# A change to a kernel

A Trainium2 kernel in raw Bass. Each change is traced through the code before it is run; then its result is given, and at the end why.

## The inputs

From the reference program:

~~~python
D_MODEL = 1024
BATCH = 1
SEQ = 512
DEPTH = 1
MIX_WIDTH = D_MODEL
DIFF_WIDTH = MIX_WIDTH // 2
RET_WIDTH = MIX_WIDTH - DIFF_WIDTH
N_DIFF_HEADS = 4
DIFF_V_DIM = DIFF_WIDTH // N_DIFF_HEADS
DIFF_QK_DIM = DIFF_V_DIM // 2
N_RET_HEADS = 4
RET_V_DIM = RET_WIDTH // N_RET_HEADS
RET_QK_DIM = RET_V_DIM // 2
DIFF_QK_COLS = N_DIFF_HEADS * 2 * DIFF_QK_DIM
RET_QK_COLS = N_RET_HEADS * RET_QK_DIM
SPLIT_SIZES = (DIFF_QK_COLS, DIFF_QK_COLS, DIFF_WIDTH, RET_QK_COLS, RET_QK_COLS, RET_WIDTH, RET_WIDTH)
SPLIT_POINTS = (512, 1024, 1536, 1792, 2048, 2560)
IN_COLS = 3072
ROPE_THETA = 500000.0
ROPE_FRACTION = 4
RET_THETA = 10000.0
Q_BLOCK = 128
RET_CHUNK = 128
N_KEYS = 128
N_EXPERTS = N_KEYS * N_KEYS
PEER_HEADS = 8
PEER_TOPK = 16
PEER_KEY_DIM = 256
PEER_TOKEN_BLOCK = 128
EPS = 1e-6
CONV_W = D_MODEL
CONV_K = 3
M_HEADS = 8
M_V = D_MODEL
M_DV = M_V // M_HEADS
M_DK = M_DV // 2
M_QK = M_HEADS * M_DK
QK_CONV_K = 4
CHUNK = 64
P_HEADS = 8
P_TOPK = 16
P_DQ = 256
def setup_inputs(seed=0):
    out = dict(first_inputs(seed))
    for name, value in second_inputs(seed + 1).items():
        if name != "x":
            out[name + "_2"] = value
    return out
def setup_inputs(seed=0):
    import zlib
    import numpy as np
    out = dict(_drawn_inputs(seed))
    spreads = {}
    factors = {'diff_lambda': 3.338,
     'norm1_pre_2': 3.222,
     'norm1_post_2': 4.41,
     'b_igate_2': 64.0,
     'mh_norm_w_2': 6.051,
     'norm2_post_2': 8.0}
    for name, (base, spread) in spreads.items():
        noise = np.random.default_rng([zlib.crc32(name.encode()), seed]).standard_normal(out[name].shape)
        drawn = base * np.exp(spread * noise) if base else spread * noise
        out[name] = __import__('jax').numpy.asarray(drawn.astype(out[name].dtype))
    for name, factor in factors.items():
        out[name] = (out[name] * factor).astype(out[name].dtype)
    return out
~~~

## The kernel

This version passes the check below. Parts that the changes do not touch are left out, as marked.

~~~python
from contextlib import ExitStack
import numpy as np
import concourse.bass as bass
from concourse import mybir
F32 = mybir.dt.float32
BF16 = mybir.dt.bfloat16
U32 = mybir.dt.uint32
ALU = mybir.AluOpType
ACT = mybir.ActivationFunctionType
AX = mybir.AxisListType.X
P = 128
D = 1024
T = 512
TB = T // P
DC = D // P
EPS = 1e-6
H = 4
QK = 64
LAMBDA_INIT = 0.2
MH = 8
# ... lines 21 to 23 left out
K = 16
SLOTS = PH * K
PAIR = 2
SLAB = DC * 512
HALF = SLAB // 2
GB = 2
RING = 6
GROUP = RING // 2
# ... lines 32 to 37 left out
BODY = 4
CK = 32
CHUNKS = NK // CK
STEPS = CK // BODY
TG = 8
# ... lines 43 to 55 left out
N_IN1, N_OUT1, N_WQ, N_Z, N_ADA, N_CONV, N_QK, N_V, N_O, N_BR, N_OUT2 = 6, 2, 4, CK // 4, 12, 6, 2, 2, 2, 8, 2
N_EXP = TILES // 2 - N_Z
LATE = CK - 4 * ROUNDS
PICKED = PH - 1
S_IN1 = 0
S_ADA = S_IN1 + N_IN1
# ... lines 62 to 67 left out
S_O2 = S_V2 + N_V
S_BR = S_O2 + N_O
# ... lines 70 to 80 left out
def tile_job(t):
    pair = t // 2
    return 2 * (3 * pair + 2 if pair < PH // 2 else PH + pair) + t % 2
class Count:
    def __init__(self, eng, sem):
        self.eng, self.sem, self.n = eng, sem, 0
    def inc(self, ins):
        self.n = self.n + 1
        return ins.then_inc(self.sem, 1)
    def wait(self):
        self.eng.wait_ge(self.sem, self.n)
def build(nc, d, out):
    with ExitStack() as ctx:
# ... lines 94 to 97 left out
        def sem(name):
            return ctx.enter_context(nc.semaphore(name))
        x_res = sb("x_res", [P, TB, D])
        xn = sb("xn", [P, TB, D])
        hT = sb("hT", [P, DC, T])
        wring = sb("wring", [P, PAIR, SLAB])
        NRING, NSPREAD = RING * 2 * D, 2 * DT * CK
        ring = sb("ring", [P, NRING + NSPREAD])
# ... lines 106 to 116 left out
        paired2 = hot2.rearrange("p k (t u) n -> p k t (u n)", u=2).rearrange("p k t (n u) -> p k t n u", u=2)
        iotab = sb("iotab", [P, NK], BF16)
        silz = sb("silz", [P, DC, N_ADA - 1 + QUAD])
        fold = sb("fold", [P, N_ADA])
        idx = sb("idx", [P, 2, RING], U32)
        dots = sb("dots", [P, RING])
        gelu = sb("gelu", [P, RING])
        coef = sb("coef", [P, RING])
        proj = ps("proj", [P, 4, 512])
        tps = ps("tps", [P, 2, 512])
# ... lines 127 to 132 stand in the diff
        gathered = xn[:, GB:2 * GB, :]
        act_z = hT[:, 0:2, 0:DT]
        coef_t = hT[:, 2:4, 0:DT]
        first_coefs = hT[:, 0:4, 0:DT]
        first_z = part(ring, NRING + NSPREAD // 2, CK * DT).rearrange("p (i t) -> p i t", t=DT)
        hot1 = hT[:, 4:4 + PARTS, 0:TG * CK].bitcast(BF16).rearrange("p c (k t n u) -> p c k t n u", k=2, n=CK, u=2)
        onehot1 = hT[:, 7, 0:TG * CK].bitcast(BF16).rearrange("p (k t n u) -> p k t n u", k=2, n=CK, u=2)
        rest = hT[:, 7, 0:DT]
        iota = gate[:, 0:NK // GB, :].rearrange("p s b -> p (s b)")
        dqT = part(ring, 0, 2048).rearrange("p (c t) -> p c t", c=4)
# ... lines 143 to 147 left out
        NTOE = 2 * T - P
# ... lines 149 to 154 left out
        stg = xn[:, :, :].rearrange("p b n -> p (b n)").rearrange("p (s b n) -> p s b n", s=2, b=TB)
# ... lines 156 to 161 left out
        lamp = part(ring, 25600, 4 * QK)
# ... lines 163 to 172 left out
        LONG, SHORT = 4, 4
# ... lines 174 to 198 left out
        vaug = part(ring, 0, TB * MH * (P + 1)).rearrange("p (b h n) -> p b h n", b=TB, h=MH)
        yaT = part(ring, 4128, 4096).rearrange("p (c t) -> p c t", c=DC)
        qT2 = part(ring, 8224, 2048).rearrange("p (c t) -> p c t", c=4)
        kT2 = part(ring, 10272, 2048).rearrange("p (c t) -> p c t", c=4)
        mixT = part(ring, 8224, 4096).rearrange("p (c t) -> p c t", c=DC)
        ymT = part(ring, 0, 4096).rearrange("p (c t) -> p c t", c=DC)
        NPT = sum(T - P * s for s in range(TB))
        mP = part(ring, 12320, 2 * NPT).rearrange("p (k n) -> p k n", k=2)
        wts = part(ring, 12320 + 2 * NPT, 1024).rearrange("p (k n) -> p k n", k=2)
        convw = part(ring, NRING + NSPREAD - 64, 56)
        hm = part(work, 0, 4096).rearrange("p (b h n) -> p b h n", b=TB, h=MH)
        hmw = part(work, 0, 4096).rearrange("p (b n) -> p b n", b=TB)
        mrow = part(work, 4096, 2560).rearrange("p (k t) -> p k t", k=5)
        sel = part(work, 6656, MH * P).rearrange("p (h m) -> p h m", h=MH)
        cx = part(work, 0, 2 * 516).rearrange("p (k n) -> p k n", k=2)
# ... lines 214 to 219 stand in the diff
        wif = part(work, 7680, 128).rearrange("p (c n) -> p c n", c=DC)
        bif = stat[0:MH, 188:190]
        acol = part(stat, 100, 32).rearrange("p (b h) -> p b h", b=TB)
        ecol = part(stat, 132, 32).rearrange("p (b h) -> p b h", b=TB)
        ss = part(stat, 0, 4)
        rstd = part(stat, 4, 4)
        mx = part(stat, 8, 4).rearrange("p (k m) -> p k m", k=2)
        nmx = part(stat, 12, 4).rearrange("p (k m) -> p k m", k=2)
        psum = part(stat, 16, 4).rearrange("p (k m) -> p k m", k=2)
        pinv = part(stat, 20, 4).rearrange("p (k m) -> p k m", k=2)
# ... lines 230 to 233 left out
        st32 = part(stat, 36, 32).rearrange("p (b h) -> p b h", b=TB)
# ... lines 235 to 243 left out
        in_x = [sem(f"in_x{tb}") for tb in range(TB)]
        in_cst, in_ident, in_g1, in_blk1 = sem("in_cst"), sem("in_ident"), sem("in_g1"), sem("in_blk1")
        sq_done, b_arg, z_ready = sem("sq_done"), sem("b_arg"), sem("z_ready")
        in_keys, in_bias, in_late, in_conv = sem("in_keys"), sem("in_bias"), sem("in_late"), sem("in_conv")
        in_lstm, in_mhg, in_post, stored = sem("in_lstm"), sem("in_mhg"), sem("in_post"), sem("stored")
        in_mod1, in_mod2, in_last, ada_stored = sem("in_mod1"), sem("in_mod2"), sem("in_last"), sem("ada_stored")
        slab = [sem(f"slab{q}") for q in range(2 * PAIR)]
        row = [sem(f"row{r}") for r in range(RING)]
        mm_done, mm_free = sem("mm_done"), sem("mm_free")
        tr_done, tr_free = sem("tr_done"), sem("tr_free")
        rms_done, xn_ready, x_ready = sem("rms_done"), sem("xn_ready"), sem("x_ready")
        rotated, lam_arg, lam_exp = sem("rotated"), sem("lam_arg"), sem("lam_exp")
        dec_arg, dec_done = sem("dec_arg"), sem("dec_done")
        sc_done, sc_max, sc_exp, a_ready = sem("sc_done"), sem("sc_max"), sem("sc_exp"), sem("a_ready")
        o_done, o_free, hn_arg, hn_done = sem("o_done"), sem("o_free"), sem("hn_arg"), sem("hn_done")
        rs_done, rp_ready, mix_ready, mix_a = sem("rs_done"), sem("rp_ready"), sem("mix_ready"), sem("mix_a")
        key_done, key_free = sem("key_done"), sem("key_free")
        g_arg, g_exp, eid_ready, idx_ready = sem("g_arg"), sem("g_exp"), sem("eid_ready"), sem("idx_ready")
        dot_done, gelu_done, coef_done = sem("dot_done"), sem("gelu_done"), sem("coef_done")
        choice_set, hot1_set, hot_ready = sem("choice_set"), sem("hot1_set"), sem("hot_ready")
        away_set, hot2_ready = sem("away_set"), sem("hot2_ready")
        spread_done, spread_free = sem("spread_done"), sem("spread_free")
        z_done, z_act, coef_t_ready = sem("z_done"), sem("z_act"), sem("coef_t_ready")
        slot_free, acc_done, acc_free = sem("slot_free"), sem("acc_done"), sem("acc_free")
        zeros_set, out_ready, paced = sem("zeros_set"), sem("out_ready"), sem("paced")
        c_silu, c_copied, qk_conv, qk_ready = sem("c_silu"), sem("c_copied"), sem("qk_conv"), sem("qk_ready")
        v_ones, if_done, if_act, ln_done = sem("v_ones"), sem("if_done"), sem("if_act"), sem("ln_done")
        rows_ready, cols_done, cols_ready, nm_done = sem("rows_ready"), sem("cols_done"), sem("cols_ready"), sem("nm_done")
# ... lines 272 to 277 stand in the diff
        ada_held, ada_done = sem("ada_held"), sem("ada_done")
        ada_dram = nc.dram_tensor("ada_rows", (1, 6 * D), F32).ap()
        def peer_sum(tb):
            return gathered[:, tb, :].rearrange("p (k n) -> p k n", k=2) if tb < GB else proj[:, 2 * (tb - GB):2 * (tb - GB) + 2, :]
        def in_pairs(t):
            return t.rearrange("p (t u) -> p t u", u=2)
        def halves_of(n):
            t = picked.rearrange("p l (q n) -> p (l q) n", n=2 * K)
            return t[:, :, 0:n], t[:, :, n:2 * n]
        def picks_of(h, m):
            t = picked.rearrange("p (b c) (q n) -> p b c q n", c=2, n=2 * K)[:, :, m, :, :]
            return (choice[:, :, m, h * K:(h + 1) * K].rearrange("p b (q u) -> p b q u", u=2), t[:, :, :, 0:2], t[:, :, :, 2:4])
        def out_row(tb):
            return hT[:, 2 * tb:2 * tb + 2, :]
# ... lines 292 to 302 left out
        TR_YM = TR_N2 + 8
        TR_F2 = TR_YM + 8
        TR_T2 = TR_F2 + 8
        @block.sync
        def _(sp):
            def quarter(q):
                return wring[:, q // 2, q % 2 * HALF:(q % 2 + 1) * HALF]
# ... lines 310 to 319 left out
            def reload(first, n, whole):
                with sp.Fori(0, n // PAIR) as it:
                    pair = it + first // PAIR
                    for q in range(2 * PAIR):
                        sp.wait_ge(mm_done, pair * 8 + (4 * (q // 2) + 4 if whole else 2 * q + 2))
                        sp.dma_start(quarter(q), d["slabs"][bass.ds(pair * 4 + (q + 4), 1)].rearrange("s p n -> (s p) n")).then_inc(slab[q], 16)
# ... lines 326 to 329 left out
            reload(S_V2, N_V + N_O, True)
            reload(S_BR, N_BR, False)
            sp.wait_ge(mm_done, 4 * S_WQ2)
# ... lines 333 to 340 left out
        def _(pool):
# ... lines 342 to 358 left out
            def pick(layer, h):
# ... lines 360 to 374 left out
                pool.tensor_tensor(a, a, b, ALU.add).then_inc(pick_last, 1)
# ... lines 376 to 385 left out
        def _(pe):
            def transposes(job, sources):
                if job >= 2:
                    pe.wait_ge(tr_free, job - 1)
                for k, s in enumerate(sources):
                    t = pe.transpose(tps[:, job % 2, k * P:(k + 1) * P], s, ident[:, :])
                t.then_inc(tr_done, 1)
# ... lines 393 to 399 left out
            def half_landed(q, pair):
                pe.wait_ge(slab[q], pair * 16 + 16)
            def bank_free(job):
                pe.wait_ge(mm_free, job + 1)
            def token_major(first, n, lhs):
                with pe.Fori(0, n // PAIR) as it:
                    pair = it + first // PAIR
                    for k in range(PAIR):
                        for tb in range(TB):
                            token_block(pair, k, tb, lhs, 4 * k + tb)
            def token_block(pair, k, tb, lhs, job):
                if tb == 0:
                    half_landed(2 * k, pair)
                bank_free(pair * 8 + job)
                for c in range(DC):
                    if tb == 0 and c == DC // 2:
                        half_landed(2 * k + 1, pair)
                    m = pe.matmul(proj[:, job % 4, :], lhs[:, c, tb * P:(tb + 1) * P],
                                  wring[:, k, c * 512:(c + 1) * 512], start=(c == 0), stop=(c == DC - 1))
                m.then_inc(mm_done, 1)
            def transposed_tile(k, j, rhs):
                for c in range(DC):
                    at = (j * DC + c) * P
                    m = pe.matmul(proj[:, j, :], wring[:, k, at:at + P], rhs[:, c, :],
                                  start=(c == 0), stop=(c == DC - 1))
                m.then_inc(mm_done, 1)
            def all_read(first):
                pe.wait_ge(mm_free, 4 * first + 4)
# ... lines 428 to 461 left out
            def modulation(rows):
                for n in rows:
                    pair, k = divmod(S_ADA + n, PAIR)
                    for half in range(2):
                        half_landed(2 * k + half, pair)
                        for c in range(4):
                            at = (4 * half + c) * 512
                            m = pe.matmul(obk[QUAD * c:QUAD * (c + 1), 1, :], silz[:, 4 * half + c, N_ADA - 1 - n:N_ADA - 1 - n + QUAD],
                                          wring[:, k, at:at + 512], start=(n == half == 0), stop=(n + 1 == N_ADA and half == 1))
                        m.then_inc(mm_done, 2)
# ... lines 472 to 544 left out
            def route(layer, first, job, norm):
                half_landed(2 * first % 4, 2 * first // 4)
                for blocks in (range(TB - 1), range(TB - 1, TB)):
                    at = slice(blocks[0] * P, (blocks[-1] + 1) * P)
# ... lines 549 to 551 left out
                    for m in range(2):
# ... lines 553 to 556 left out
                        if blocks[0]:
                            i.then_inc(mm_done, 1)
                all_read(first)
                pe.wait_ge(in_keys, 16 * (layer + 1))
                def key_scores(g):
                    pe.wait_ge(mm_free, 4 * first + 2 * head_half(g // 2) + g % 2 + 1 + 4)
# ... lines 563 to 569 left out
                for h in range(1, PH):
                    half = 2 * first + head_half(h)
# ... lines 572 to 583 left out
            def expert_tile(k, j, of=range(DC)):
                for c in of:
                    at = j * D + c * P
                    m = pe.matmul(proj[:, j, 0:DT], wring[:, k, at:at + P], hT[:, c, GB * P:T],
                                  start=(c == 0), stop=(c == DC - 1))
                if c == DC - 1:
                    m.then_inc(mm_done, 1)
# ... lines 591 to 617 left out
            def experts(layer, first, job):
                pe.wait_ge(tr_free, job + 2)
                for g in range(SGROUPS):
                    t, half = LATE + g // 2, g % 2
# ... lines 622 to 632 left out
                def dots_tile(tile, j):
                    k, at = j // 2, (j % 2) * HALF
# ... lines 635 to 639 left out
                def sum_tile(tile, coefs, k, at, jobs):
# ... lines 641 to 646 left out
                    m.then_inc(mm_done, jobs)
# ... lines 648 to 656 left out
                half_landed(0, (first + CK // BODY) // PAIR)
                dots_tile(CK, 0)
                for c in range(1, CHUNKS):
                    def step(it, last):
                        pair = it + (first + CK // BODY) // PAIR + (c - 1) * STEPS
                        for j in range(BODY):
                            if j < BODY - 1:
                                half_landed(j + 1, pair)
                            elif not last:
                                half_landed(0, pair + 1)
# ... lines 667 to 671 left out
                    with pe.Fori(0, STEPS - ends) as it:
# ... lines 673 to 680 left out
            all_read(S_CONV)
            for n in range(2):
                half_landed(n, S_CONV // PAIR)
            for n, blocks in enumerate((ENDS[:GB], ENDS[GB:])):
                at = slice(blocks[0] * P, (blocks[-1] + 1) * P)
                for tb in blocks:
                    job = ENDS.index(tb)
                    pe.wait_ge(xn_ready, 2 * TB + job + 1)
                    for k in range(2):
                        transposes(TR_N2 + 2 * job + k, [xn[:, OPENED[tb], (4 * k + c) * P:(4 * k + c + 1) * P] for c in range(4)])
                pe.wait_ge(tr_free, TR_N2 + 4 * n + 4)
                for j in range(4):
                    for c in range(DC):
                        w = (j * DC + c) * P
                        m = pe.matmul(proj[:, j, at], wring[:, 0, w:w + P], hT[:, c, at], start=(c == 0), stop=(c == DC - 1))
                    if n:
                        m.then_inc(mm_done, 1)
            transposed_slab(1, S_CONV // PAIR)
            transposed(S_CONV + PAIR, N_CONV - PAIR, hT)
            pe.wait_ge(in_lstm, 16 * 4)
            for g in range(2):
                for c in range(DC):
                    m = pe.matmul(obk[0:MH, g, :], wif[:, c, g * MH:(g + 1) * MH], hT[:, c, :],
                                  start=(c == 0), stop=(c == DC - 1))
            m.then_inc(if_done, 1)
            all_read(S_QK2)
            transposed(S_QK2, N_QK, hT)
            pe.wait_ge(rows_ready, 1)
            for g, r in enumerate((2, 4)):
                for b in range(TB):
                    t = pe.transpose(tps[:, g, b * MH:(b + 1) * MH], mrow[0:MH, r, b * P:(b + 1) * P], ident[0:MH, 0:MH])
            t.then_inc(cols_done, 1)
            def gate_rows(h):
                if h >= 2:
                    pe.wait_ge(w_arg, TB * (h - 1))
                pe.matmul(tps[:, h % 2, :], sel[0:MH, h, :], mrow[0:MH, 3, :], start=True, stop=True).then_inc(nm_done, 1)
            def lstm_scores(h):
                q = slice(QK * (h % 2), QK * (h % 2) + QK)
# ... lines 719 to 725 stand in the diff
                if h:
                    pe.wait_ge(num_free, h)
                for b in range(TB):
                    for s in range(b + 1):
                        at = sum(T - P * u for u in range(s)) + (b - s) * P
                        m = pe.matmul(obk[:, b // 2, (b % 2) * 256:(b % 2) * 256 + P + 1], mP[:, h % 2, at:at + P],
                                      vaug[:, s, h, :], start=(s == 0), stop=(s == b))
                m.then_inc(num_done, 1)
            all_read(S_V2)
            token_major(S_V2, N_V, hT)
            pe.wait_ge(cols_ready, 2)
            gate_rows(0)
            gate_rows(1)
# ... lines 739 to 744 stand in the diff
                        gate_rows(h)
# ... lines 746 to 767 stand in the diff
                tb, k = divmod(n, N_OUT2)
                token_block(S_OUT2 // PAIR, k, tb, mixT, n)
                if k and tb:
                    block_transposes(TR_F2, 3, tb - 1)
            route(1, S_WQ2, TR_F2, 3)
            more_tiles(S_WQ2, PH, LATE)
            choices(1, TR_T2)
            experts(1, S_EXP2, TR_T2)
        @block.scalar
        def _(act):
# ... lines 778 to 783 left out
            def rms(tb, src):
                dst = xn[:, tb, :]
# ... lines 786 to 789 left out
            def both_squares(tb, z):
                def junk(k):
                    return hT[:, 4 * (tb - GB) + 2 * k:4 * (tb - GB) + 2 * k + 2, :] if tb >= GB else halved(rows[:, tb, k * D:(k + 1) * D])
# ... lines 793 to 797 left out
            def both_roots(at, n):
                act.wait_ge(b_arg, n)
                act.activation(roots[:, 0, at], meanq[:, 0, at], ACT.Sqrt, bias=epsc)
                act.activation(roots[:, 1, at], bothq[:, at], ACT.Sqrt, bias=epsc2).then_inc(rms_done, 1)
            def turned(job, n, dst):
                for j in range(n):
                    act.wait_ge(tr_done, job + j + 1)
                    act.activation(dst(j), tps[:, (job + j) % 2, :].rearrange("p (c t) -> p c t", c=4),
                                   ACT.Copy).then_inc(tr_free, 1)
            def block_turned(job, n, tb):
                turned(job + 2 * n, 2, lambda j: hT[:, 4 * j:4 * j + 4, tb * P:(tb + 1) * P])
            def norm_turned(job, t):
                turned(job, 2 * TB, lambda j: t[:, 4 * (j % 2):4 * (j % 2) + 4, (j // 2) * P:(j // 2 + 1) * P])
            def take(s, tb, dst, func):
                act.wait_ge(mm_done, 4 * s + tb + 1)
                act.activation(dst, proj[:, tb, :], func).then_inc(mm_free, 1)
# ... lines 814 to 861 left out
            def a_turned(n):
# ... lines 863 to 865 left out
                act.activation(aT[:, n % 2, :], tps[:, (TR_A + n) % 2, :], ACT.Copy).then_inc(tr_free, 1)
            def o_taken(n):
                h, tb = divmod(n, TB)
                act.wait_ge(o_done, n + 1)
                act.activation(xn[:, tb, h * P:(h + 1) * P], obk[:, 0, 0:P], ACT.Copy).then_inc(o_free, 1)
# ... lines 871 to 877 left out
            def head_root(n):
                act.wait_ge(hn_arg, n + 1)
                t = sv16[:, :, n - 1] if n else st16
                root(t, t, P, hn_done)
            for h in range(H):
                n = H * TB + h
                act.wait_ge(o_done, n + 1)
                act.activation(xn[:, :, 512 + h * P:512 + (h + 1) * P],
                               (tps if h % 2 else obk)[:, 0, :].rearrange("p (b n) -> p b n", b=TB), ACT.Copy).then_inc(o_free, 1)
# ... lines 887 to 890 left out
            act.wait_ge(mm_done, 4 * S_OUT1)
            act.activation(ada_parts, obk[:, 1, :].rearrange("p (k n) -> p k n", k=2), ACT.Copy).then_inc(mm_free, 4 * N_ADA)
            turned(TR_MIX, 2 * TB, lambda j: hT[:, 4 * (j // TB):4 * (j // TB) + 4, (j % TB) * P:(j % TB + 1) * P])
            act.wait_ge(ada_done, 1)
            act.activation(ada_rows, obk[0:N_ADA, 0, :].rearrange("p (k n) -> p k n", k=2), ACT.Copy).then_inc(ada_held, 1)
            act.wait_ge(ada_held, 1)
            act.dma_start(ada_dram.rearrange("o (p k n) -> (o p) k n", p=N_ADA, k=2), ada_rows).then_inc(ada_stored, 16)
            def route(layer, first, func):
                for h in range(PH):
                    for m in range(2):
                        g, n = 2 * h + m, 4 * first + 2 * head_half(h) + m
                        act.wait_ge(mm_done, n + 1)
                        act.wait_ge(key_done, layer * HP + g + 1)
                        act.activation(qT[:, g % 4, :], proj[:, n % 4, :], ACT.Copy).then_inc(mm_free, 1)
                    if h % 2:
                        more_gelus(first, h - 1, h + 1, func)
            def more_gelus(first, a, b, func):
                for t in range(a, b):
                    n = 4 * first + tile_job(t)
                    act.wait_ge(mm_done, n + 1)
                    act.activation(first_z[:, t, :], proj[:, n % 4, 0:DT], func).then_inc(mm_free, 1)
# ... lines 912 to 917 left out
            def spread_take(layer, c, g, k, token):
                act.wait_ge(spread_done, g + ((layer * CHUNKS + c) * SGROUPS + 1 + 2))
                act.activation(spread[:, c % 2, bass.ds(token, TG), :], tps[:, k, 0:TG * CK].rearrange("p (t n) -> p t n", t=TG),
                               ACT.Copy).then_inc(spread_free, 1)
            def hot2_group(layer, c, g, k, token, of):
# ... lines 923 to 928 left out
                at = slice(of.start, of.stop)
                act.activation(hot2[:, k, at, :], hot2[:, k, at, :], ACT.Relu, bias=1.0, scale=-1.0).then_inc(hot2_ready, 1)
# ... lines 931 to 936 left out
            def experts(layer, first, job, func, dense_squares):
                more_gelus(first, PH, LATE, func)
                gates(layer)
                for b in range(TB - GB):
# ... lines 941 to 944 left out
                    act.activation(away[:, b * P:(b + 1) * P], bank[:, 1, :], ACT.Copy, scale=-1.0).then_inc(tr_free, 1)
# ... lines 946 to 962 left out
                for c in range(CHUNKS):
# ... lines 964 to 967 left out
                    if c == 1:
                        act.wait_ge(mm_done, 4 * first + CK - 2)
# ... lines 970 to 997 left out
            for tb in range(TB):
                act.wait_ge(mm_free, 4 * (S_OUT1 + 1) + tb + 1 + 4)
# ... lines 1000 to 1008 left out
            def sums_squared():
                for n, tb in enumerate(range(GB, TB)):
                    act.wait_ge(mm_free, 4 * S_EXP1 + 4 * N_EXP // (TB - GB) * (n + 1) + 4)
# ... lines 1012 to 1027 left out
            for t, n in ((tri[:, :], "tri"), (bif, "b_if"), (wif, "w_if"), (sel[0:MH, :, :], "sel")):
                act.dma_start(t, d[n]).then_inc(in_lstm, 16)
            act.wait_ge(x_ready, TB)
            for j in range(DC):
                job = 4 * S_CONV + 3 * j
                act.wait_ge(mm_done, job + 1)
                if j >= 2:
                    act.wait_ge(mm_free, job - 3 + 4)
                act.activation(csb[:, j % 2, :], proj[:, job % 4, :], ACT.Copy).then_inc(c_copied, 1)
            act.wait_ge(if_act, 1)
            steps.inc(act.activation(mrow[0:MH, 0, :], mrow[0:MH, 1, :], ACT.Abs))
            steps.wait()
            steps.inc(act.activation(mrow[0:MH, 0, :], mrow[0:MH, 0, :], ACT.Exp, scale=-1.0))
            steps.wait()
            act.activation(mrow[0:MH, 0, :], mrow[0:MH, 0, :], ACT.Ln, bias=1.0).then_inc(ln_done, 1)
            act.wait_ge(if_act, 2)
            act.activation(mrow[0:MH, 4, :], mrow[0:MH, 4, :], ACT.Exp, scale=-1.0).then_inc(rows_ready, 1)
            act.wait_ge(mm_free, 4 * S_QK2 + 4)
            act.wait_ge(qk_conv, 1)
            def qk_silu(j):
                act.wait_ge(qk_conv, j + 2)
                act.activation((qT2 if j < 4 else kT2)[:, j % 4, :], ctmp[:, j % 2, :], ACT.Silu).then_inc(qk_ready, 1)
            for j in range(N_QK * 4):
                act.wait_ge(mm_done, 4 * S_QK2 + j + 1)
                if j >= 2:
                    act.wait_ge(qk_conv, j)
                act.activation(cx[:, j % 2, 3:3 + T], proj[:, j % 4, :], ACT.Copy).then_inc(mm_free, 1)
                if j:
                    qk_silu(j - 1)
            qk_silu(N_QK * 4 - 1)
            act.wait_ge(cols_done, 1)
            for g, t in enumerate((acol, ecol)):
                act.activation(t, tps[:, g, 0:TB * MH].rearrange("p (b h) -> p b h", b=TB),
                               ACT.Copy).then_inc(cols_ready, 1)
            for s in range(N_V):
                for tb in range(TB):
                    act.wait_ge(mm_done, 4 * (S_V2 + s) + tb + 1)
# ... lines 1065 to 1082 stand in the diff
                    act.wait_ge(mixT_ready, (n - 4) // 2 + 1)
                act.activation(sig[:, n % 4, :], proj[:, (2 * n) % 4, :], ACT.Sigmoid).then_inc(g_sig, 1)
            act.wait_ge(mixT_ready, DC)
            for k, n in enumerate(("norm1_post_2", "norm2_pre_2")):
                act.dma_start(post[:, k, :], d[n]).then_inc(in_post, 16)
            act.dma_start(subk, d["keys2"]).then_inc(in_keys, 16)
            for tb in range(TB):
                act.wait_ge(mm_done, 4 * S_OUT2 + 2 * tb + 2)
                rms(tb, proj[:, 2 * (tb % 2):2 * (tb % 2) + 2, :])
                if tb:
# ... lines 1093 to 1111 left out
        def _(v):
            steps = Count(v, vec)
            def link(ins):
                steps.inc(ins)
                steps.wait()
# ... lines 1117 to 1120 left out
            for k, (s, n) in enumerate(((mm_free, 4), (key_done, 4), (key_free, 4), (slot_free, RING), (spread_done, 2),
# ... lines 1122 to 1128 left out
            def normed(n, tb, gain):
                inverse_rms(n, tb)
                return v.scalar_tensor_tensor(xn[:, tb, :], x_res[:, tb, :], rstd[:, tb:tb + 1], gain, ALU.mult, ALU.mult)
# ... lines 1132 to 1141 left out
            def rotate(n, s, src, half, cos, sin):
                v.wait_ge(mm_free, 4 * (s + 1) + 4)
# ... lines 1144 to 1152 left out
                v.tensor_tensor(x2, t[2], t[3], ALU.add).then_inc(rotated, 1)
# ... lines 1154 to 1167 left out
            for h in range(H):
                link(v.tensor_scalar(decay[:, h, :], dist[:, 0, :], lgam[:, h:h + 1], None, ALU.mult))
                v.scalar_tensor_tensor(decay[:, h, :], dist[:, 1, :], lgam[:, H + h:H + h + 1], decay[:, h, :],
                                       ALU.mult, ALU.add).then_inc(dec_arg, 1)
            def maxima(n):
# ... lines 1173 to 1176 left out
                v.tensor_scalar(nmx[:, n % 2, :], mx[:, n % 2, :], -QK ** -0.5, None, ALU.mult).then_inc(sc_max, 1)
            def mixed(n):
# ... lines 1179 to 1185 left out
                v.scalar_tensor_tensor(atile[:, k, :], prob[:, k, 1, :], pinv[:, k, 1:2], atile[:, k, :],
                                       ALU.mult, ALU.add).then_inc(a_ready, 1)
            for n in range(H * TB + 1):
# ... lines 1189 to 1192 left out
                if n == 2:
                    v.wait_ge(mm_free, 4 * S_ADA + 4)
# ... lines 1195 to 1199 left out
            def attention_squares():
                v.wait_ge(o_free, H * TB)
                link(v.tensor_tensor(sq16, a, a, ALU.mult))
                v.tensor_reduce(st16, sq16, AX, ALU.add).then_inc(hn_arg, 1)
# ... lines 1204 to 1208 left out
            def head_moments(h):
# ... lines 1210 to 1215 left out
                v.tensor_reduce(sv16[:, :, h], sq16[:, :, h, :], AX, ALU.add).then_inc(hn_arg, 1)
# ... lines 1217 to 1222 left out
            for h in range(H):
# ... lines 1224 to 1226 left out
                for j in range(TB):
                    v.wait_ge(rs_done, TB * h + j + 1)
                    at = (TB - 1 - j) * P
# ... lines 1230 to 1242 left out
            for s in range(N_OUT1):
                for tb in range(TB):
                    v.wait_ge(mm_done, 4 * (S_OUT1 + s) + tb + 1)
                    c = slice(512 * s, 512 * (s + 1))
                    v.tensor_tensor(x_res[:, tb, c], x_res[:, tb, c], proj[:, tb, :], ALU.add).then_inc(mm_free, 1)
# ... lines 1248 to 1270 left out
            def choose(layer, h):
                s = tops[:, :, 2 * h:2 * h + 2, :]
                c = cand
                for i0, i1, n in ((0, LONG, K), (LONG, K, SHORT)):
                    box = [P, TB, i1 - i0, n]
                    at = 0 if i0 == 0 else LONG * K
# ... lines 1277 to 1323 left out
            def chosen(layer):
                v.wait_ge(picks_done, (layer + 1) * PICKED)
                v.tensor_tensor(expg, best, best[:, :, :, 0:1].to_broadcast([P, TB, PH, K]), ALU.subtract).then_inc(g_arg, 1)
                v.scalar_tensor_tensor(eid.rearrange("p n b -> p b n"), choice[:, 0:GB, 0, :], float(NK), choice[:, 0:GB, 1, :],
                                       ALU.mult, ALU.add).then_inc(eid_ready, GB)
# ... lines 1329 to 1343 left out
            def row_coefs(layer, u, h, n=GROUP):
                at = slice(h * GROUP, h * GROUP + n)
# ... lines 1346 to 1349 left out
            def row_sums(layer, u, h, n=GROUP, first=0):
                v.wait_ge(coef_done, u * 2 + (layer * GROUPS + h + 1))
                for r in range(h * GROUP + first, h * GROUP + n):
                    v.wait_ge(slot_free, u * RING + (layer * GB * SLOTS + r - 1 + RING))
                    v.scalar_tensor_tensor(gathered[:, r % GB, :], rows[:, r, D:2 * D], coef[:, r:r + 1], gathered[:, r % GB, :],
                                           ALU.mult, ALU.add).then_inc(slot_free, 1)
            def gate_parts(job):
                for b in range(TB - GB):
                    at = slice(b * P, (b + 1) * P)
# ... lines 1359 to 1363 left out
            def hot_group(layer, c, g, k, token, pair, both=False):
                first = (layer * CHUNKS + c) * SGROUPS
                tok, pair = bass.ds(token, TG), bass.ds(pair, TG // 2)
# ... lines 1367 to 1376 left out
                v.tensor_tensor(hot1[:, :, k, :, :, :].rearrange("p c t n u -> p t c n u"), bcast(onehot1[:, k, :, :, :], 2, box),
                                bcast(parts[:, pair, :, :], 3, box), ALU.mult).then_inc(hot_ready, 1)
            def first_pass_coefs(layer, first, tile, j):
                v.wait_ge(mm_done, tile + (4 * first - 3))
                v.tensor_tensor(first_coefs[:, j % 4, :], first_z[:, bass.ds(tile, 1), :].rearrange("p i t -> p (i t)"),
                                spread[:, 0, :, bass.ds(tile, 1)].rearrange("p t n -> p (t n)"), ALU.mult).then_inc(coef_t_ready, 1)
            def tile_coefs(layer, first, c, key, j):
                tile = key + c * CK
                v.wait_ge(z_act, tile + (layer * (TILES - CK) - CK + 1 + 4))
                v.wait_ge(mm_done, tile * 2 + (4 * first - CK - 2))
# ... lines 1387 to 1389 left out
            def experts(layer, first, job, dense, dense_squared, last_opened):
# ... lines 1391 to 1412 left out
                for c in range(CHUNKS):
                    v.wait_ge(spread_free, (layer * CHUNKS + c + 1) * SGROUPS + 2)
                    if c == 0:
                        v.wait_ge(mm_free, 4 * first + 4)
                    if c == 1:
                        v.wait_ge(mm_done, 4 * first + CK - 1)
# ... lines 1419 to 1450 left out
            def summed(tb):
# ... lines 1452 to 1455 left out
                else:
                    i.then_inc(mm_free, 4 * N_EXP // (TB - GB))
            def gained(tb):
                if tb < GB:
                    v.wait_ge(acc_free, tb + 1)
                else:
                    v.wait_ge(mm_free, 4 * S_EXP1 + 4 * N_EXP // (TB - GB) * (tb - GB + 1) + 4)
                v.tensor_tensor(scaled[:, tb, :], x_res[:, tb, :], late[:, 0, :], ALU.mult).then_inc(z_ready, 1)
            def both(at, n):
                v.wait_ge(sq_done, n)
                v.scalar_tensor_tensor(bothq[:, at], meanq[:, 0, at], EPS, meanq[:, 1, at], ALU.mult, ALU.add).then_inc(b_arg, 1)
# ... lines 1467 to 1480 left out
            def modulated(place, tb, src, inverse, scale, shift):
                link(v.scalar_tensor_tensor(xn[:, place, :], src[:, tb, :], inverse, scale, ALU.mult, ALU.mult))
                v.tensor_tensor(xn[:, place, :], xn[:, place, :], shift, ALU.add).then_inc(xn_ready, 1)
# ... lines 1484 to 1501 left out
            for j in range(DC):
                job, k = 4 * S_CONV + 3 * j, j % 2
                v.wait_ge(c_copied, j + 1)
                v.wait_ge(mm_done, job + 2)
                v.tensor_tensor(cx[:, k, 2:2 + T], csb[:, k, :], proj[:, (job + 1) % 4, :], ALU.mult).then_inc(mm_free, 2)
                v.wait_ge(mm_free, job + 2 + 4)
                link(v.tensor_scalar(ctmp[:, k, :], cx[:, k, 0:T], convw[:, 3 * j:3 * j + 1], None, ALU.mult))
                for t in (1, 2):
                    link(v.scalar_tensor_tensor(ctmp[:, k, :], cx[:, k, t:t + T], convw[:, 3 * j + t:3 * j + t + 1],
                                                ctmp[:, k, :], ALU.mult, ALU.add))
                v.wait_ge(mm_done, job + 3)
                v.tensor_tensor(yaT[:, j, :], ctmp[:, k, :], proj[:, (job + 2) % 4, :], ALU.mult).then_inc(mm_free, 1)
            v.wait_ge(in_lstm, 16 * 4)
            v.wait_ge(if_done, 1)
            g = [mrow[0:MH, k, :] for k in range(5)]
            v.tensor_scalar(g[2], obk[0:MH, 0, :], bif[:, 0:1], None, ALU.add)
            link(v.tensor_scalar(g[1], obk[0:MH, 1, :], bif[:, 1:2], None, ALU.add))
# ... lines 1519 to 1522 left out
            link(v.tensor_tensor_scan(g[4], g[0], g[1], 0.0, ALU.mult, ALU.add))
            link(v.tensor_tensor(g[2], g[2], g[4], ALU.subtract))
            link(v.tensor_tensor_scan(g[3], g[2], g[2], 0.0, ALU.max, ALU.max))
            link(v.tensor_tensor(g[4], g[4], g[3], ALU.add))
            v.tensor_scalar(g[3], g[3], -1.0, None, ALU.mult).then_inc(if_act, 1)
            v.wait_ge(mm_free, 4 * S_QK2 + 4)
            v.memset(cx[:, :, 0:3], 0.0).then_inc(qk_conv, 1)
            for j in range(N_QK * 4):
                k, w = j % 2, 24 + 4 * j
                v.wait_ge(mm_free, 4 * S_QK2 + j + 1 + 4)
                if j >= 2:
                    v.wait_ge(qk_ready, j - 1)
                link(v.tensor_scalar(ctmp[:, k, :], cx[:, k, 0:T], convw[:, w:w + 1], None, ALU.mult))
                for t in (1, 2, 3):
                    i = v.scalar_tensor_tensor(ctmp[:, k, :], cx[:, k, t:t + T], convw[:, w + t:w + t + 1],
                                               ctmp[:, k, :], ALU.mult, ALU.add)
                    if t < 3:
                        link(i)
                    else:
                        i.then_inc(qk_conv, 1)
            v.memset(vaug[:, :, :, P:P + 1], 1.0).then_inc(v_ones, 1)
            def weight_arg(n):
                h, s = divmod(n, TB)
                v.wait_ge(nm_done, h + 1)
                if n >= 2:
                    v.wait_ge(p_ready, n - 1)
                v.tensor_scalar(wts[:, n % 2, s * P:T], tps[:, h % 2, s * P:T], acol[:, s, h:h + 1], 0.0,
                                ALU.add, ALU.min).then_inc(w_arg, 1)
            def weighted(n):
                h, s = divmod(n, TB)
                at = sum(T - P * u for u in range(s))
                if h >= 2 and s == 0:
# ... lines 1555 to 1561 stand in the diff
            nums = obk[:, :, :].rearrange("p k (e n) -> p (k e) n", e=2)
            def head_out(h):
                v.wait_ge(num_done, h + 1)
                dn = nums[:, :, P:P + 1].rearrange("p b n -> p (b n)")
                link(v.tensor_scalar(den, dn, -1.0, None, ALU.mult))
                link(v.tensor_tensor(den, den, dn, ALU.max))
                link(v.tensor_tensor(den, den, ecol[:, :, h], ALU.max))
                link(v.reciprocal(dinv, den))
                v.tensor_tensor(hm[:, :, h, :], nums[:, :, 0:P], bcast(dinv, 2, [P, TB, P]), ALU.mult).then_inc(num_free, 1)
            v.wait_ge(cols_ready, 2)
            for n in range(MH * TB + 1):
                if n < MH * TB:
                    weight_arg(n)
                if n:
                    weighted(n - 1)
                    if n % TB == 0 and n > TB:
# ... lines 1578 to 1596 stand in the diff
                v.wait_ge(mm_done, 4 * S_BR + 2 * n + 2)
                if n >= 4:
                    v.wait_ge(mixT_ready, (n - 4) // 2 + 1)
                v.tensor_tensor(sig[:, n % 4, :] if m else br1[:, j % 2, :], sig[:, n % 4, :], proj[:, (2 * n + 1) % 4, :],
                                ALU.mult).then_inc(mm_free, 2)
                if m:
                    v.wait_ge(mm_free, 4 * S_BR + 2 * n + 2 + 4)
                    v.tensor_tensor(mixT[:, j, :], br1[:, j % 2, :], sig[:, n % 4, :], ALU.add).then_inc(mixT_ready, 1)
            v.wait_ge(in_post, 16 * 2)
            v.wait_ge(in_mod2, 16)
            v.tensor_tensor(mod2[:, 0, :], mod2[:, 0, :], post[:, 0, :], ALU.mult)
            link(v.scalar_tensor_tensor(mod2[:, 2, :], mod2[:, 2, :], 1.0, post[:, 1, :], ALU.add, ALU.mult))
            for tb in range(TB):
                inverse_rms(RMS_F2 + 2 * tb + 1, tb)
                v.scalar_tensor_tensor(hmw[:, tb, :].rearrange("p (k n) -> p k n", k=2), proj[:, 2 * (tb % 2):2 * (tb % 2) + 2, :],
                                       rstd[:, tb:tb + 1], mod2[:, 0, :].rearrange("p (k n) -> p k n", k=2),
                                       ALU.mult, ALU.mult).then_inc(mm_free, 2)
                v.wait_ge(mm_free, 4 * S_OUT2 + 2 * tb + 2 + 4)
                v.tensor_tensor(x_res[:, tb, :], x_res[:, tb, :], hmw[:, tb, :], ALU.add).then_inc(x_ready, 1)
# ... lines 1616 to 1621 left out
            for n, tb in enumerate(ENDS):
# ... lines 1623 to 1626 left out
                v.tensor_tensor(x, x, out_row(tb), ALU.add).then_inc(out_ready, 1)
def by_rows(w):
    return w.reshape(DC, P, -1, 512).transpose(2, 1, 0, 3).reshape(-1, P, SLAB)
def by_tiles(tiles):
    t = np.stack(tiles).reshape(-1, 4, DC, P, P)
    return t.transpose(0, 3, 1, 2, 4).reshape(-1, P, SLAB)
def by_experts(u, v):
    ut = u.reshape(NK, NK, DC, P).transpose(0, 3, 2, 1).reshape(NK, P, D)
# ... lines 1635 to 1653 left out
def constants():
# ... lines 1655 to 1663 left out
    sel = np.zeros((MH, MH, P), np.float32)
    sel[np.arange(MH), np.arange(MH)] = 1.0
# ... lines 1666 to 1715 left out
~~~

## The check

Each version is built for the chip and then run in the instruction-level simulator with its race detector on. The run must end, and the outputs must be finite and agree with the reference within bounds. A version can fail by a data race, a semaphore race, a deadlock, NaN or inf, wrong values, a read of memory that it has not written, or a refusal by the build. The simulator fills memory that was never written with NaN and refuses most reads of bytes that still belong to an earlier tile.

## Change 1, to the kernel above

~~~diff
--- before.py
+++ after.py
@@ -127,6 +127,8 @@
         obk = ps("obk", [P, 2, 512])
         def part(t, at, n):
             return t[:, at:at + n]
+        def lstm_bank(s):
+            return proj[:, 1, T - P:T] if s == TB - 1 else proj[:, s, 0:T - s * P]
         rows = part(ring, 0, NRING).rearrange("p (r n) -> p r n", r=RING)
         spread = part(ring, NRING, NSPREAD).rearrange("p (k t n) -> p k t n", k=2, t=DT)
         work = part(ring, 16384, 8192)
@@ -214,6 +216,8 @@
         csb = part(work, 1040, 1024).rearrange("p (k n) -> p k n", k=2)
         ctmp = part(work, 2064, 1024).rearrange("p (k n) -> p k n", k=2)
         sig = part(work, 5120, 2048).rearrange("p (k n) -> p k n", k=4)
+        hsq = part(ring, 8224, 4096).rearrange("p (b h n) -> p b h n", b=TB, h=MH)
+        opre = xn[:, :, 0:512]
         br1 = part(work, 7168, 1024).rearrange("p (k n) -> p k n", k=2)
         mhg = part(work, 4096, D)
         post = part(work, 4096, 2 * D).rearrange("p (k n) -> p k n", k=2)
@@ -272,6 +276,7 @@
         w_arg, w_exp, p_ready, num_done, num_free = (sem("w_arg"), sem("w_exp"), sem("p_ready"), sem("num_done"),
                                                      sem("num_free"))
         ym_part, g_sig, mixT_ready = sem("ym_part"), sem("g_sig"), sem("mixT_ready")
+        o_sig = sem("o_sig")
         pick_arg, pick_step, picks_done = sem("pick_arg"), sem("pick_step"), sem("picks_done")
         pick_last = sem("pick_last")
         vec, act_s = sem("vec"), sem("act_s")
@@ -719,7 +724,7 @@
                 for s in range(TB):
                     if h:
                         pe.wait_ge(p_ready, TB * (h - 1) + s + 1)
-                    pe.matmul(proj[:, s, s * P:T], kT2[q, h // 2, s * P:(s + 1) * P], qT2[q, h // 2, s * P:T],
+                    pe.matmul(lstm_bank(s), kT2[q, h // 2, s * P:(s + 1) * P], qT2[q, h // 2, s * P:T],
                               start=True, stop=True).then_inc(rs_done, 1)
             def lstm_values(h):
                 pe.wait_ge(p_ready, TB * (h + 1))
@@ -739,6 +744,16 @@
             all_read(S_O2)
             pe.wait_ge(qk_ready, 8)
             pe.wait_ge(v_ones, 1)
+            def output_half(n):
+                tb, half = divmod(n, 2)
+                half_landed(half, S_O2 // PAIR)
+                if half == 0:
+                    pe.wait_ge(mm_free, 4 * S_O2 + tb + 4)
+                for c in range(4 * half, 4 * half + 4):
+                    m = pe.matmul(proj[:, 3, :], hT[:, c, tb * P:(tb + 1) * P], wring[:, 0, c * 512:(c + 1) * 512],
+                                  start=(c == 0), stop=(c == DC - 1))
+                if half:
+                    m.then_inc(mm_done, 1)
             for h in range(MH + 1):
                 if h < MH:
                     if h >= 2:
@@ -746,22 +761,31 @@
                     lstm_scores(h)
                 if h:
                     lstm_values(h - 1)
-            pe.wait_ge(num_free, MH)
-            token_major(S_O2, N_O, hT)
-            pe.wait_ge(ym_part, N_O * TB)
+                    output_half(h - 1)
+            def ym_transposes(k, tb):
+                pe.wait_ge(ym_part, k * TB + tb + 1)
+                transposes(TR_YM + k * TB + tb, [hmw[:, tb, (4 * k + c) * P:(4 * k + c + 1) * P] for c in range(4)])
             for tb in range(TB):
-                for k in range(2):
-                    transposes(TR_YM + 2 * tb + k, [hmw[:, tb, (4 * k + c) * P:(4 * k + c + 1) * P] for c in range(4)])
+                token_block(S_O2 // PAIR, 1, tb, hT, 4 + tb)
+            for tb in range(TB):
+                ym_transposes(0, tb)
+            def branch_tile(pair, k, j):
+                if j % 2 == 0:
+                    half_landed(2 * k + j // 2, pair)
+                bank_free(pair * 8 + (4 * k + j))
+                transposed_tile(k, j, (hT, yaT, hT, ymT)[j])
+            for j in range(3):
+                branch_tile(S_BR // PAIR, 0, j)
+            for tb in range(TB):
+                ym_transposes(1, tb)
             pe.wait_ge(tr_free, TR_YM + 8)
-            all_read(S_BR)
-            with pe.Fori(0, N_BR // PAIR) as it:
-                pair = it + S_BR // PAIR
+            branch_tile(S_BR // PAIR, 0, 3)
+            for j in range(4):
+                branch_tile(S_BR // PAIR, 1, j)
+            with pe.Fori(1, N_BR // PAIR) as it:
                 for k in range(PAIR):
-                    for j, rhs in enumerate((hT, yaT, hT, ymT)):
-                        if j % 2 == 0:
-                            half_landed(2 * k + j // 2, pair)
-                        bank_free(pair * 8 + (4 * k + j))
-                        transposed_tile(k, j, rhs)
+                    for j in range(4):
+                        branch_tile(it + S_BR // PAIR, k, j)
             all_read(S_OUT2)
             pe.wait_ge(mixT_ready, DC)
             for n in range(N_OUT2 * TB):
@@ -1065,18 +1089,24 @@
                     act.activation(vaug[:, tb, 4 * s:4 * s + 4, 0:P], proj[:, tb, :].rearrange("p (h n) -> p h n", h=4),
                                    ACT.Copy).then_inc(mm_free, 1)
             act.dma_start(mhg, d["mh_norm_w_2"]).then_inc(in_mhg, 16)
+            def output_taken(tb):
+                act.wait_ge(mm_done, 4 * S_O2 + tb + 1)
+                act.activation(opre[:, tb, :], proj[:, 3, :], ACT.Copy).then_inc(mm_free, 1)
             for n in range(MH * TB):
-                s = n % TB
+                h, s = divmod(n, TB)
                 act.wait_ge(w_arg, n + 1)
                 act.activation(wts[:, n % 2, s * P:T], wts[:, n % 2, s * P:T], ACT.Exp).then_inc(w_exp, 1)
+                if s == TB - 1 and h >= 2 and h % 2 == 0:
+                    output_taken(h // 2 - 1)
+            output_taken(TB - 1)
+            act.wait_ge(mm_free, 4 * S_O2 + TB + 4)
+            act.activation(opre, opre, ACT.Sigmoid).then_inc(o_sig, 1)
             act.wait_ge(hn_arg, H + 2)
             root(st32, st32, P, hn_done)
-            for n in range(N_O * TB):
+            for n in range(TB, N_O * TB):
                 act.wait_ge(mm_done, 4 * S_O2 + n + 1)
-                if n >= 4:
-                    act.wait_ge(ym_part, n - 3)
                 act.activation(sig[:, n % 4, :], proj[:, n % 4, :], ACT.Sigmoid).then_inc(mm_free, 1)
-            norm_turned(TR_YM, ymT)
+            turned(TR_YM, 2 * TB, lambda j: ymT[:, 4 * (j // TB):4 * (j // TB) + 4, (j % TB) * P:(j % TB + 1) * P])
             for n in range(2 * DC):
                 act.wait_ge(mm_done, 4 * S_BR + 2 * n + 1)
                 if n >= 4:
@@ -1555,7 +1585,7 @@
                     v.wait_ge(num_done, h - 1)
                 v.wait_ge(rs_done, H * TB + n + 1)
                 v.wait_ge(w_exp, n + 1)
-                link(v.scalar_tensor_tensor(mP[:, h % 2, at:at + T - s * P], proj[:, s, s * P:T], QK ** -0.5,
+                link(v.scalar_tensor_tensor(mP[:, h % 2, at:at + T - s * P], lstm_bank(s), QK ** -0.5,
                                             wts[:, n % 2, s * P:T], ALU.mult, ALU.mult))
                 dg = mP[:, h % 2, at:at + P]
                 v.tensor_tensor(dg, dg, tri[:, :], ALU.mult).then_inc(p_ready, 1)
@@ -1578,19 +1608,21 @@
                         head_out(n // TB - 2)
             head_out(MH - 1)
             v.wait_ge(num_free, MH)
-            x32 = xn[:, :, :].rearrange("p b (h n) -> p b h n", h=MH)
-            link(v.tensor_tensor(x32, hm, hm, ALU.mult))
-            v.tensor_reduce(st32, x32, AX, ALU.add).then_inc(hn_arg, 1)
+            link(v.tensor_tensor(hsq, hm, hm, ALU.mult))
+            v.tensor_reduce(st32, hsq, AX, ALU.add).then_inc(hn_arg, 1)
             v.wait_ge(hn_done, H + 2)
             link(v.reciprocal(st32, st32))
             link(v.tensor_tensor(hm, hm, bcast(st32, 3, [P, TB, MH, P]), ALU.mult))
             v.wait_ge(in_mhg, 16)
             link(v.tensor_tensor(hmw, hmw, bcast(mhg, 1, [P, TB, D]), ALU.mult))
+            v.wait_ge(o_sig, 1)
             for n in range(N_O * TB):
                 s, tb = divmod(n, TB)
                 c = slice(512 * s, 512 * (s + 1))
-                v.wait_ge(mm_free, 4 * S_O2 + n + 1 + 4)
-                v.tensor_tensor(hmw[:, tb, c], hmw[:, tb, c], sig[:, n % 4, :], ALU.mult).then_inc(ym_part, 1)
+                if s:
+                    v.wait_ge(mm_free, 4 * S_O2 + n + 1 + 4)
+                v.tensor_tensor(hmw[:, tb, c], hmw[:, tb, c], sig[:, n % 4, :] if s else opre[:, tb, :],
+                                ALU.mult).then_inc(ym_part, 1)
             for n in range(2 * DC):
                 j, m = divmod(n, 2)
                 v.wait_ge(g_sig, n + 1)
~~~

### Trace

1. The diff, in order.
 - `lstm_bank(s)`: s=0 is `proj` bank 0, columns 0:512; s=1 is bank 1, 0:384; s=2 is bank 2, 0:256; s=3 is bank 1, 384:512.
 - `hsq` is a new view of `ring` 8224..12320. `opre` is `xn[:, :, 0:512]`.
 - `o_sig` is a new semaphore.
 - PE scores write `lstm_bank(s)`.
 - PE `output_half(n)` accumulates the first O2 slab in bank 3 between heads.
 - PE tail: the `num_free` wait and `all_read(S_BR)` go. Slab 1, the `TR_YM` jobs and the first branch pair are reordered.
 - ACT: `output_taken`, a sigmoid over `opre`, sigmoids only for n=4..7, and `turned` with k-major jobs.
 - DVE: `weighted` reads `lstm_bank(s)`, squares go to `hsq`, and `o_sig` gates the multiply.

2. `hsq` covers `qT2` (8224..10272) and `kT2` (10272..12320) and ends where `mP` begins. The last readers are the scores of head 7. DVE waited `rs_done` for n=31 before `head_out(MH - 1)`, so those reads are over. `mixT` shares the bytes but is written later by DVE.

3. `opre`: could a reader of old `xn` remain? The last printed PE readers are the `TR_N2` transposes, and ACT consumes those through `tr_done` before it fills `hT`. ACT writes `opre[:, tb, :]` for tb 0..3, waits `mm_free >= 4 * S_O2 + TB + 4` for its own four copies, then runs the sigmoid in place and raises `o_sig`. DVE reads after `o_sig` reaches 1. The bytes are written under that name first.

4. `output_half` counts. n=0 (tb 0, half 0) follows values of head 0; n=1 finishes and raises `mm_done` to 4·S_O2+1. n=2 waits `mm_free >= 4·S_O2+1+4`, which `output_taken(0)` gives, after exp n=11. Can that block? Exp 11 needs `weight_arg(11)`, hence `p_ready` 10, hence the scores of head 2, issued in iteration 2. Iteration 3 blocks only after its scores and values, and ACT reaches `output_taken(0)` without needing those beyond exp 11. The middle trip is alike: `output_taken(1)` follows exp 19 and needs n=3 from iteration 4, which needs `p_ready` 16. The last, `output_taken(3)`, follows the loop and needs n=7 from iteration 8. No cycle.

5. The open accumulation in bank 3: half 0 opens with `start=(c == 0)`, then a score group runs before half 1. The Trainium skill's PSUM page says a `first_mm` clears written bits over its whole bank. With s=3 moved to bank 1, no score touches bank 3, and values use `obk`. The partial sum survives.

6. The tail. `lstm_values(7)` waits `p_ready` 32, so all score banks are read before slab 1 is written; the removed `num_free` wait guarded `obk`, which the tail's first jobs do not touch. `token_block` jobs 4..7 wait `mm_free` 4·S_O2+5..+8, met by the four `output_taken`. `branch_tile` j=0 waits 4·S_O2+9, met by sigmoid n=4 on bank 0; j=3 waits 4·S_O2+12, met by n=7. This covers the removed `all_read(S_BR)`.

7. Slab reload: with `whole`, quarters 0 and 1 wait `mm_done` 4·S_O2+4, reached at `output_half(7)`, after the last use of `wring[:, 0]`. Quarters 2 and 3 wait +8. Both follow the reads.

8. `ym_transposes(k, tb)` waits `ym_part` k·4+tb+1, matching DVE's s-major order; `turned` sends job j to channels 4·(j//4) and block j%4. Mapping agrees. PE waits `tr_free` `TR_YM + 8` before the tile with `ymT`. `sig` is rewritten for branch n=0 only after job 7's `tr_done`, which implies `ym_part` 8, so the removed ACT wait leaves nothing open.

9. Bank 1 within one head. `lstm_scores(0)` has no `p_ready` wait: s=0, 1, 2, 3 issue in a row, each raising `rs_done`. DVE `weighted(1)` waits `rs_done >= H * TB + 2` and reads bank 1, 0:384. Does anything make s=3's write to bank 1, 384:512, finish first? `w_exp` 2 rests on `w_arg` 2, which rests on `nm_done` 1 from `gate_rows(0)`, issued before the scores. `mm_free` is not involved. Nothing orders the PE write of s=3 against the DVE read of s=1. The bytes are disjoint; the bank and all four quadrants are the same.

10. Across heads, with h=3. Scores s=1 wait `p_ready >= 10`, meaning `weighted(9)` is done, and write bank 1, 0:384. DVE still has `weighted(11)`, which reads bank 1, 384:512 for head 2; it waits only `rs_done` 28 and `w_exp` 12, neither of which depends on the new write. The write of s=3 waits `p_ready >= 12`, but then `weighted(13)` can read bank 1 while it runs. At h=7 it repeats with `p_ready` 26 against `weighted(27)`. In the old code each s had its own bank, so the per-s `p_ready` count ordered it.

11. Weight of this: the Trainium skill's PSUM page states that a TensorE write with a VectorE read in one bank and quadrant collides even at disjoint columns, and that the guard must be by bank. The likely spacing is some DVE instructions, so an actual overlap in time is not certain, but no semaphore excludes it.

12. Forecast: space, counts, accumulation and the reordered tail close. What stays open is bank 1, shared by s=1 and s=3 with no order between PE and DVE, repeated for every head. If the detector judges by order per bank, the version fails as a data race; if it looks only at bytes or true overlap, it passes. The first is the more likely.

Verdict before the run: it fails with a data race (chance of passing: 38 in 100).

### Result

The version failed with a data race.

~~~text
PsumBankConflict: PSUM bank conflict (core 0): DVE READ(proj) and the earlier PE WRITE(proj) both use PSUM bank 1, partitions 0-31, and nothing orders them: the earlier instruction is PE instruction #5982 and engine DVE is only synchronized with PE instructions through #5980.
Prior Instruction I-4628 :  PE Matmult out=[dt.float32@proj_set+896:[[2048, 128], [1, 128]]] in=[dt.float32@ring_set+8608:[[28672, 64], [1, 128]], dt.float32@ring_set+10656:[[28672, 64], [1, 128]]] start_tensor_calc=True stop_tensor_calc=True tile_size=(64, 128) tile_position=(0, 0)  update:S[rs_done]++1
Current Instruction I-17318 : DVE TensorScalarPtr wait:S[w_exp]>=2 out=[dt.float32@ring_set+12832:[[28672, 128], [1, 384]]] in=[dt.float32@proj_set+512:[[2048, 128], [1, 384]], 0.125, dt.float32@ring_set+15520:[[28672, 128], [1, 384]]] op0=AluOpType.mult reverse0=False op1=AluOpType.mult reverse1=False apply_transpose=False is_tensor_scalar_addr=False is_scalar_tensor_tensor=True is_tensor_tensor_scan=False negate_second_output=False  update:S[vec]++1
~~~

## Trying a fix

Step 9 found it: `proj_set+896` is head 0's s=3 write, PE #5982; DVE's `proj_set+512` read is s=1, ordered only through #5980. Step 10 adds the next-head case. The `p_ready` waits in `lstm_scores` must guard bank 1 in both directions, keeping bank 3 free.

~~~diff
--- before.py
+++ after.py
@@ -723,6 +723,8 @@
                 q = slice(QK * (h % 2), QK * (h % 2) + QK)
                 for s in range(TB):
-                    if h:
-                        pe.wait_ge(p_ready, TB * (h - 1) + s + 1)
+                    if s == TB - 1:
+                        pe.wait_ge(p_ready, TB * h + 2)
+                    elif h:
+                        pe.wait_ge(p_ready, TB * (h - 1) + (TB if s == 1 else s + 1))
                     pe.matmul(lstm_bank(s), kT2[q, h // 2, s * P:(s + 1) * P], qT2[q, h // 2, s * P:T],
                               start=True, stop=True).then_inc(rs_done, 1)
~~~

Score s=3 now follows `weighted(4h+1)`, and the next head's s=1 follows `weighted(4h+3)`, so both bank 1 crossings are ordered. The new risk is deadlock. `weighted(4h+1)` comes before `weight_arg(4h+4)`, and the next `gate_rows` precedes the next scores, so no cycle appears. A second fault hidden in the reordered tail or in left-out lines remains possible. Chance of passing: 82 in 100.

The patched version passed the check.

The pass bears out the cause and the counts, with no deadlock and no second fault in the reordered tail; the patched version was not run on a chip. The patch cures the fault and keeps bank 3 free. It gives up overlap: scores s=1 and s=2 of a later head wait for `weighted(4h-1)`, and s=3, with `lstm_values` and `output_half` queued behind it, waits for `weighted(4h+1)`. No other place needs mending.

## Why change 1 failed

The rule that decides is one bank and quadrant rather than bytes. It is in the message and in the Trainium skill's PSUM page. In the kernel before, `proj[:, s, s * P:T]` gave each s its own bank, so `rs_done` and `p_ready` covered every pair.

That page measured `PSUM_COLLISION` and wrong reads on trn2 when such accesses overlap, disjoint columns included, so on a chip the run can end with that error and wrong data; whether these two overlap in time there was not run.

The trace in hindsight. Step 9 decided it. The result settles the doubt left in step 12: for PSUM accesses by two different engines the check judges by bank and quadrant and by order, not by bytes. It does not settle step 11's doubt about overlap in time. Recounted: step 4's `p_ready` 10, step 6's +5 to +12, step 10's 10, 28 and 26 all hold. Step 10's later heads are unordered too, but the failing run stopped at the first pair; the patched version orders both. Step 11's "The likely spacing is some DVE instructions" was a guess, and step 3 spoke only of printed readers of `xn`. The trace named no second fault, and the patched version showed none.

To carry over. When a change packs two PSUM regions into one bank to free another, check every semaphore that ordered each region by itself: accesses by two different engines to one bank and quadrant, here a PE write and a DVE read, need an order even at disjoint columns, including the first trip where a wait is skipped.
